# Reordering the tail of the input-projection phase: value transposes, first decay logits and modulation rows moved around the last projection step

A Trainium2 kernel in raw Bass, reviewed for correctness before it was run.

## The reference

~~~python
import jax, jax.numpy as jnp
from jax import lax
import numpy as np
D_MODEL = 1024
BATCH = 1
SEQ = 128
DEPTH = 1
DEC_BATCH = 1
DEC_SEQ = 512
PAST_LEN = 128
GRID_W = 64
HEAD_DIM = 64
N_Q_HEADS = 8
N_KV_HEADS = 2
GQA_GROUP = N_Q_HEADS // N_KV_HEADS
D_ATTN = N_Q_HEADS * HEAD_DIM
D_KV = N_KV_HEADS * HEAD_DIM
RWKV_HEAD = 64
N_RWKV_HEADS = 8
D_RWKV = N_RWKV_HEADS * RWKV_HEAD
DECAY_LORA = 32
AAA_LORA = 32
GATE_LORA = 96
D_RWKV_IN = 3 * D_RWKV + 2 * DECAY_LORA + 2 * AAA_LORA + GATE_LORA
D_IN = D_ATTN + 2 * D_KV + D_RWKV_IN
D_MIX = D_ATTN + D_RWKV
RWKV_SPLITS = [D_RWKV, 2 * D_RWKV, 3 * D_RWKV, 3 * D_RWKV + 2 * DECAY_LORA, 3 * D_RWKV + 2 * DECAY_LORA + 2 * AAA_LORA]
N_GROUPS = 4
EXPERTS_PER_GROUP = 4
N_EXPERTS = N_GROUPS * EXPERTS_PER_GROUP
TOP_K_FINE = 2
D_EXPERT = 512
Q_BLOCK = 128
ROPE_THETA = 10000.0
NORM_EPS = 1e-6
GN_EPS = 64e-5
DECAY_SCALE = 0.6065306597
kernel_name = 'hymba_gqa_rwkv7_hmoe_diffusion_step'
def rms_norm(x, g):
    xf = x.astype(jnp.float32)
    y = xf * lax.rsqrt(jnp.mean(xf * xf, axis=-1, keepdims=True) + NORM_EPS)
    return (y * g.astype(jnp.float32)).astype(x.dtype)
def modulate(x, g, shift, scale):
    return rms_norm(x, g) * (1 + scale[:, None, :]) + shift[:, None, :]
def rope_2d(x, row, col):
    half = HEAD_DIM // 2
    inv = ROPE_THETA ** (-jnp.arange(0, half, 2, dtype=jnp.float32) / half)
    def rot(xa, pos):
        ang = pos.astype(jnp.float32)[:, None] * inv[None, :]
        cos, sin = jnp.cos(ang), jnp.sin(ang)
        x1, x2 = jnp.split(xa.astype(jnp.float32), 2, axis=-1)
        return jnp.concatenate([x1 * cos - x2 * sin, x1 * sin + x2 * cos], axis=-1)
    return jnp.concatenate([rot(x[..., :half], row), rot(x[..., half:], col)], axis=-1).astype(x.dtype)
def block_attention(q, k, v):
    B, Hk, G, Tq, hd = q.shape
    nb = Tq // Q_BLOCK
    qb = jnp.moveaxis(q.reshape(B, Hk, G, nb, Q_BLOCK, hd), 3, 0)
    scale = HEAD_DIM ** -0.5
    def one(qblk):
        s = jnp.einsum('bkgqd,bksd->bkgqs', qblk, k).astype(jnp.float32) * scale
        p = jax.nn.softmax(s, axis=-1).astype(v.dtype)
        return jnp.einsum('bkgqs,bksd->bkgqd', p, v)
    ob = lax.map(one, qb)
    return jnp.moveaxis(ob, 0, 3).reshape(B, Hk, G, Tq, hd)
def centred_shift(p, mu):
    zero = jnp.zeros_like(p[:, :1])
    prev = jnp.concatenate([zero, p[:, :-1]], axis=1)
    nxt = jnp.concatenate([p[:, 1:], zero], axis=1)
    return p + mu[0] * (prev - p) + mu[1] * (nxt - p)
def rwkv7_scan(r, w, k, v, kk, b, s0, reverse):
    def step(S, inp):
        r_t, w_t, k_t, v_t, kk_t, b_t = inp
        sa = jnp.einsum('bhvk,bhk->bhv', S, kk_t)
        S = S * w_t[:, :, None, :] - sa[..., None] * b_t[:, :, None, :] + v_t[..., None] * k_t[:, :, None, :]
        return S, jnp.einsum('bhvk,bhk->bhv', S, r_t)
    xs = tuple(jnp.moveaxis(a, 1, 0) for a in (r, w, k, v, kk, b))
    S, y = lax.scan(step, s0, xs, reverse=reverse)
    return jnp.moveaxis(y, 0, 1), S
def rwkv7_group(rw, lp, ctx_state):
    B, T, _ = rw.shape
    f32 = jnp.float32
    hd = lambda t: t.reshape(B, T, N_RWKV_HEADS, RWKV_HEAD)
    rw = centred_shift(rw, lp['mu_shift'])
    r, k, v, wd, ad, gd = jnp.split(rw, RWKV_SPLITS, axis=-1)
    decay_logit = lp['w0'] + jnp.einsum('btzl,zlc->btzc', jnp.tanh(wd.reshape(B, T, 2, DECAY_LORA)), lp['w_lora_up'])
    decay = jnp.exp(-DECAY_SCALE * jax.nn.sigmoid(decay_logit.astype(f32)))
    a = jax.nn.sigmoid((lp['a0'] + jnp.einsum('btzl,zlc->btzc', ad.reshape(B, T, 2, AAA_LORA), lp['a_lora_up'])).astype(f32))
    g = jnp.einsum('btl,lc->btc', jax.nn.sigmoid(gd), lp['g_lora_up']).astype(f32)
    r, k, v = r.astype(f32), k.astype(f32), v.astype(f32)
    kk = hd(k * lp['k_k'].astype(f32))
    kk = (kk * lax.rsqrt(jnp.sum(kk * kk, axis=-1, keepdims=True) + 1e-12)).reshape(B, T, D_RWKV)
    k_dir = k[:, :, None, :] * (1.0 + (a - 1.0) * lp['k_a'].astype(f32))
    b_dir = kk[:, :, None, :] * a
    if ctx_state is None:
        s0 = jnp.zeros((B, 2, N_RWKV_HEADS, RWKV_HEAD, RWKV_HEAD), f32)
    else:
        s0 = ctx_state.astype(f32)
    y_f, s_f = rwkv7_scan(hd(r), hd(decay[:, :, 0]), hd(k_dir[:, :, 0]), hd(v), hd(kk), hd(b_dir[:, :, 0]), s0[:, 0], False)
    y_b, s_b = rwkv7_scan(hd(r), hd(decay[:, :, 1]), hd(k_dir[:, :, 1]), hd(v), hd(kk), hd(b_dir[:, :, 1]), s0[:, 1], True)
    y = y_f + y_b
    mean = jnp.mean(y, axis=-1, keepdims=True)
    var = jnp.mean(jnp.square(y - mean), axis=-1, keepdims=True)
    y = ((y - mean) * lax.rsqrt(var + GN_EPS)).reshape(B, T, D_RWKV) * lp['ln_x_g'].astype(f32) + lp['ln_x_b'].astype(f32)
    bonus = jnp.sum(hd(r * k) * lp['r_k'].astype(f32), axis=-1, keepdims=True) * hd(v)
    y = (y + bonus.reshape(B, T, D_RWKV)) * g
    return y.astype(rw.dtype), jnp.stack([s_f, s_b], axis=1)
def token_mixer(h, lp, row, col, ctx_k, ctx_v, ctx_state):
    B, T, _ = h.shape
    proj = jnp.einsum('btd,de->bte', h, lp['w_in'])
    q, k, v, rw = jnp.split(proj, [D_ATTN, D_ATTN + D_KV, D_ATTN + 2 * D_KV], axis=-1)
    q = rms_norm(q.reshape(B, T, N_Q_HEADS, HEAD_DIM), lp['q_norm_g']).transpose(0, 2, 1, 3)
    k = rms_norm(k.reshape(B, T, N_KV_HEADS, HEAD_DIM), lp['k_norm_g'])
    v = v.reshape(B, T, N_KV_HEADS, HEAD_DIM)
    if ctx_k is None:
        keys, vals = k.transpose(0, 2, 1, 3), v.transpose(0, 2, 1, 3)
    else:
        q = rope_2d(q, row, col)
        keys = jnp.concatenate([rope_2d(k.transpose(0, 2, 1, 3), row, col), ctx_k.astype(k.dtype).transpose(0, 2, 1, 3)], axis=2)
        vals = jnp.concatenate([v.transpose(0, 2, 1, 3), ctx_v.astype(v.dtype).transpose(0, 2, 1, 3)], axis=2)
    o = block_attention(q.reshape(B, N_KV_HEADS, GQA_GROUP, T, HEAD_DIM), keys, vals)
    attn_out = o.reshape(B, N_Q_HEADS, T, HEAD_DIM).transpose(0, 2, 1, 3).reshape(B, T, D_ATTN)
    rwkv_out, state = rwkv7_group(rw, lp, ctx_state)
    out = jnp.einsum('btc,cd->btd', jnp.concatenate([attn_out, rwkv_out], axis=-1), lp['w_out'])
    return out, (k, v, state)
def hier_moe(h, lp):
    B, T, D = h.shape
    f32 = jnp.float32
    x = h.reshape(B * T, D)
    lc = jnp.einsum('nd,dg->ng', x, lp['router_c']).astype(f32) + lp['router_c_b'].astype(f32)
    pc = jax.nn.softmax(lc, axis=-1)
    g_idx = jnp.argmax(lc, axis=-1)
    g_hot = jax.nn.one_hot(g_idx, N_GROUPS, dtype=f32)
    g_w = jnp.sum(pc * g_hot, axis=-1, keepdims=True)
    lf = (jnp.einsum('nd,de->ne', x, lp['router_f']).astype(f32) + lp['router_f_b'].astype(f32)).reshape(-1, N_GROUPS, EXPERTS_PER_GROUP)
    lf_sel = jnp.einsum('nge,ng->ne', lf, g_hot)
    top_w, top_i = lax.top_k(jax.nn.softmax(lf_sel, axis=-1), TOP_K_FINE)
    top_w = top_w / jnp.sum(top_w, axis=-1, keepdims=True)
    expert_id = g_idx[:, None] * EXPERTS_PER_GROUP + top_i
    combine = jnp.sum(jax.nn.one_hot(expert_id, N_EXPERTS, dtype=f32) * (g_w * top_w)[..., None], axis=1)
    out = jnp.zeros_like(x)
    for e in range(N_EXPERTS):
        hid = jax.nn.silu(x @ lp['exp_gate'][e]) * (x @ lp['exp_up'][e])
        out = out + combine[:, e:e + 1].astype(x.dtype) * (hid @ lp['exp_down'][e])
    return out.reshape(B, T, D)
def trunk_layer(x, cond, lp, row, col, ctx_k, ctx_v, ctx_state):
    mod = jnp.einsum('bd,de->be', jax.nn.silu(cond), lp['w_mod']) + lp['b_mod']
    sh1, sc1, g1, sh2, sc2, g2 = jnp.split(mod, 6, axis=-1)
    mix, ctx_out = token_mixer(modulate(x, lp['norm1_g'], sh1, sc1), lp, row, col, ctx_k, ctx_v, ctx_state)
    x = x + g1[:, None, :] * mix
    x = x + g2[:, None, :] * hier_moe(modulate(x, lp['norm2_g'], sh2, sc2), lp)
    return x, ctx_out
def setup_inputs(seed: int = 0) -> dict:
    key = jax.random.key(seed)
    ks = iter(jax.random.split(key, 48))
    f32 = jnp.float32
    nrm = lambda shape, s: jax.random.normal(next(ks), shape, f32) * s
    D, L = D_MODEL, DEPTH
    return {
        'x_prompt': nrm((BATCH, SEQ, D), 1.0),
        'x_sample': nrm((DEC_BATCH, DEC_SEQ, D), 1.0),
        'cache_k': nrm((DEC_BATCH, L, PAST_LEN, N_KV_HEADS, HEAD_DIM), 1.0),
        'cache_v': nrm((DEC_BATCH, L, PAST_LEN, N_KV_HEADS, HEAD_DIM), 1.0),
        'state_rwkv': nrm((DEC_BATCH, L, 2, N_RWKV_HEADS, RWKV_HEAD, RWKV_HEAD), 0.3),
        'c': nrm((DEC_BATCH, D), 1.0),
        'c_ctx': nrm((D,), 1.0),
        'w_mod': nrm((L, D, 6 * D), D ** -0.5),
        'b_mod': nrm((L, 6 * D), 0.02),
        'norm1_g': 1.0 + nrm((L, D), 0.02),
        'norm2_g': 1.0 + nrm((L, D), 0.02),
        'w_in': nrm((L, D, D_IN), D ** -0.5),
        'mu_shift': jax.random.uniform(next(ks), (L, 2, D_RWKV_IN), f32, 0.0, 0.5),
        'q_norm_g': 1.0 + nrm((L, HEAD_DIM), 0.02),
        'k_norm_g': 1.0 + nrm((L, HEAD_DIM), 0.02),
        'w0': nrm((L, 2, D_RWKV), 0.5),
        'w_lora_up': nrm((L, 2, DECAY_LORA, D_RWKV), DECAY_LORA ** -0.5),
        'a0': nrm((L, 2, D_RWKV), 0.5),
        'a_lora_up': nrm((L, 2, AAA_LORA, D_RWKV), AAA_LORA ** -0.5),
        'g_lora_up': nrm((L, GATE_LORA, D_RWKV), GATE_LORA ** -0.5),
        'k_k': 0.85 + nrm((L, D_RWKV), 0.02),
        'k_a': 1.0 + nrm((L, D_RWKV), 0.02),
        'r_k': nrm((L, N_RWKV_HEADS, RWKV_HEAD), 0.1),
        'ln_x_g': 1.0 + nrm((L, D_RWKV), 0.02),
        'ln_x_b': nrm((L, D_RWKV), 0.02),
        'w_out': nrm((L, D_MIX, D), D_MIX ** -0.5),
        'router_c': nrm((L, D, N_GROUPS), D ** -0.5),
        'router_c_b': nrm((L, N_GROUPS), 0.01),
        'router_f': nrm((L, D, N_EXPERTS), D ** -0.5),
        'router_f_b': nrm((L, N_EXPERTS), 0.01),
        'exp_gate': nrm((L, N_EXPERTS, D, D_EXPERT), D ** -0.5),
        'exp_up': nrm((L, N_EXPERTS, D, D_EXPERT), D ** -0.5),
        'exp_down': nrm((L, N_EXPERTS, D_EXPERT, D), D_EXPERT ** -0.5),
    }
def reference(x_prompt, x_sample, cache_k, cache_v, state_rwkv, c, c_ctx, w_mod, b_mod, norm1_g, norm2_g, w_in, mu_shift, q_norm_g, k_norm_g, w0, w_lora_up, a0, a_lora_up, g_lora_up, k_k, k_a, r_k, ln_x_g, ln_x_b, w_out, router_c, router_c_b, router_f, router_f_b, exp_gate, exp_up, exp_down):
    rows = x_sample.shape[1] // GRID_W
    row = jnp.repeat(jnp.arange(rows, dtype=jnp.int32), GRID_W)
    col = jnp.tile(jnp.arange(GRID_W, dtype=jnp.int32), rows)
    cond_ctx = c_ctx[None, :]
    y_prompt, y_sample = x_prompt, x_sample
    ks, vs, ss = [], [], []
    for l in range(DEPTH):
        lp = dict(w_mod=w_mod[l], b_mod=b_mod[l], norm1_g=norm1_g[l], norm2_g=norm2_g[l], w_in=w_in[l],
                  mu_shift=mu_shift[l], q_norm_g=q_norm_g[l], k_norm_g=k_norm_g[l], w0=w0[l], w_lora_up=w_lora_up[l],
                  a0=a0[l], a_lora_up=a_lora_up[l], g_lora_up=g_lora_up[l], k_k=k_k[l], k_a=k_a[l], r_k=r_k[l],
                  ln_x_g=ln_x_g[l], ln_x_b=ln_x_b[l], w_out=w_out[l], router_c=router_c[l], router_c_b=router_c_b[l],
                  router_f=router_f[l], router_f_b=router_f_b[l], exp_gate=exp_gate[l], exp_up=exp_up[l], exp_down=exp_down[l])
        y_prompt, (k_l, v_l, s_l) = trunk_layer(y_prompt, cond_ctx, lp, None, None, None, None, None)
        ks.append(k_l)
        vs.append(v_l)
        ss.append(s_l)
        y_sample, _ = trunk_layer(y_sample, c, lp, row, col, cache_k[:, l], cache_v[:, l], state_rwkv[:, l])
    new_cache_k = jnp.stack(ks, axis=1)
    new_cache_v = jnp.stack(vs, axis=1)
    new_state_rwkv = jnp.stack(ss, axis=1)
    return (y_prompt, y_sample, new_cache_k, new_cache_v, new_state_rwkv)
_drawn_inputs = setup_inputs
def setup_inputs(seed=0):
    import zlib
    import numpy as np
    out = dict(_drawn_inputs(seed))
    spreads = {}
    factors = {'state_rwkv': 4.462,
     'q_norm_g': 8.0,
     'k_norm_g': 8.276,
     'k_k': 3.271,
     'ln_x_g': 34.895,
     'ln_x_b': 37.06,
     'router_c_b': 28.974,
     'router_f_b': 78.778,
     'cache_k': 8.0,
     'cache_v': 8.0,
     'norm2_g': 4.031}
    for name, (base, spread) in spreads.items():
        noise = np.random.default_rng([zlib.crc32(name.encode()), seed]).standard_normal(out[name].shape)
        drawn = base * np.exp(spread * noise) if base else spread * noise
        out[name] = __import__('jax').numpy.asarray(drawn.astype(out[name].dtype))
    for name, factor in factors.items():
        out[name] = (out[name] * factor).astype(out[name].dtype)
    return out
~~~

## The kernel before

This version passed the check below.

Parts that the change does not touch are left out, as marked.

~~~python
from contextlib import ExitStack
import numpy as np
import concourse.bass as bass
from concourse import mybir
F32 = mybir.dt.float32
I32 = mybir.dt.int32
ACT = mybir.ActivationFunctionType
ALU = mybir.AluOpType
AX = mybir.AxisListType
P = 128
D = 1024
KT = D // P
T_CTX, T_LAT = 128, 512
T = T_CTX + T_LAT
NTT = T // P
HD = 64
NQ, NKV = 8, 2
D_ATTN = NQ * HD
D_KV = NKV * HD
D_QKV = D_ATTN + 2 * D_KV
PAST = 128
D_RWKV = 512
NC4 = D_RWKV // P
LORA_IN = 128
GATE_LORA = 96
NET = 14
C = 64
NCH = T // C
DS = 0.6065306597
NG, EPG, NE = 4, 4, 16
FE = 512
QROWS = 32
CAPQ = (4, 3, 5, 2, 2, 4, 2, 2, 4, 3, 3, 3, 3, 4, 2, 2)
FIXED = (1, 0)
STORED = sum(CAPQ) // 4 - 2
RANK_OF = (14, 15, 0, 8, 9, 1, 10, 11, 2, 4, 5, 6, 7, 3, 12, 13)
NR = sum(CAPQ) // 4
NOV = 12
SPARE_ROW = NE * T
EPS = 1e-6
GN_EPS = 64e-5
GRID_W = 64
BIG = 3.0e38
_CONST = {}
def _const_cols():
    at = 0
    for name, n in (("ident", P), ("sel", 2 * P), ("istack", C), ("upto", 2 * P), ("blockones", P),
                    ("spare", P), ("eye32", 32), ("eye16", 256),
                    ("rope_c", 4 * HD), ("rope_s", 4 * HD), ("nsel", 40), ("bsel", NTT * P),
                    ("ones", P), ("stricttri", P), ("prio", 4), ("tile_iota", NE), ("expert_row", NE),
                    ("tie", NE), ("rank_of", NE), ("cap_rows", NE), ("out_row", NE), ("gain_rows", 1)):
        _CONST[name] = (at, n)
        at += n
# ... lines 54 to 56 left out
NCONST = _const_cols()
EARLY_CONST = 3 * P
def const_table():
# ... lines 60 to 67 left out
    put("ones", np.ones((P, P)))
    put("gain_rows", np.isin(q % 4, (0, 1)))
    same = half[:, None] == half[None]
    put("blockones", same)
# ... lines 72 to 118 left out
def build(nc, x_prompt, x_sample, cache_k, cache_v, state_rwkv, c, c_ctx, w_mod, b_mod, norm1_g, norm2_g, w_in,
# ... lines 120 to 123 left out
    with ctx:
        phase_sems = []
        def sem(name):
            one = nc.alloc_semaphore(name)
# ... lines 128 to 130 left out
        arena = ctx.enter_context(nc.sbuf_tensor("arena", [P, 53000], F32))
        ps = ctx.enter_context(nc.psum_tensor("ps", [P, 8, 512], F32))
# ... lines 133 to 158 left out
        nsel, bsel, sel = cst("nsel"), cst("bsel", NTT, P), cst("sel", 2, P)
        mu = take(2, NET)
        mu_c0 = take(NET)
        a0v = take(2, NC4)
        kkv, kav, ka1v, rkv, lngv, lnbv = (take(NC4) for _ in range(6))
        gq, gk = take(HD), take(HD)
        LORA_AT = top[0]
# ... lines 166 to 176 left out
        COND_AT = top[0]
        cond32 = take(KT, 35)
        vcache = take(P)
        back_i = ctx.enter_context(nc.sbuf_tensor("back_i", [P, 2 * NTT], I32))
        slot_i = ctx.enter_context(nc.sbuf_tensor("slot_i", [P, 2 * NTT], I32))
        plan_i = ctx.enter_context(nc.sbuf_tensor("plan_i", [P, 2 * NE], I32))
        over_i = ctx.enter_context(nc.sbuf_tensor("over_i", [P, 1 + 2 * NOV], I32))
        CB = top[0]
        rws = view(CB, NET, T)
        qk = view(CB + NET * T, NTT, D_ATTN + D_KV)
        vv = view(CB + NET * T + NTT * (D_ATTN + D_KV), NTT, D_KV)
        R = CB + NET * T + NTT * D_QKV
        attn_d = nc.dram_tensor("attn_scratch", (P, NC4 * T), F32, kind="Internal").ap()
        bonus_d = nc.dram_tensor("bonus_scratch", (P, NC4 * T), F32, kind="Internal").ap()
        xg_d = nc.dram_tensor("gathered_tokens", (SPARE_ROW + P, D), F32, kind="Internal").ap()
        yg_d = nc.dram_tensor("expert_outputs", (NR * P, D), F32, kind="Internal").ap()
        mod_d = nc.dram_tensor("mod_scratch", (2, 4 * D), F32, kind="Internal").ap()
        MIX_SUMS_END = R + 4 * T + T + PAST + 8 * NC4 * T + 2 * NTT * D_RWKV + 24 * P + T + 120
# ... lines 195 to 202 left out
        modrow = view(at, 2, 512); at += 1024
        brow2 = view(at, 2, 512); at += 1024
        junk = htmp
        kcache = view(at, P); at += P
        ztile = view(LORA_AT + D_RWKV, 512)
        z_set, z_done = sem("ztile_set"), nc.alloc_semaphore("zero_done")
        ZERO_BEHIND = {6: range(0, 7), 7: (7,), 8: (8,), 9: (9,), 10: (10,)}
        ZERO_LATE = range(11, NE)
# ... lines 211 to 214 left out
        E_ORDER = [12, 13] + list(range(4, 12)) + list(range(4))
        RW_ORDER = [3, 1, 2, 0]
# ... lines 217 to 224 left out
        ORDER_MOD = (2, 3, 0, 1)
        def chunk_of(what):
            kind, j = what
            if kind in ("mod", "mod2"):
                at_j = 512 * (ORDER_MOD[j] if kind == "mod" else MOD1 + j)
                return w_mod[0][:, at_j:at_j + 512].rearrange("(p k) n -> p k n", k=KT), 512
            lo, hi = ((0, 512), (512, 768))[j] if kind == "qkv" else (768 + 512 * j, min(768 + 512 * (j + 1), 2528))
            return w_in[0][:, lo:hi].rearrange("(k p) n -> p k n", p=P), hi - lo
        def slot_of(what):
            return slots[what]
# ... lines 235 to 239 left out
        cond_zero, cond_ready, cond_sig = sem("cond_zero"), sem("cond_ready"), sem("cond_sig")
        mod_cp, gain_ok, mod2_mm, mod2_cp, red_mm, row_ok, row_tmp = (sem(n) for n in (
            "mod_copied", "gain_ok", "mod2_mm", "mod2_copied", "mod2_red_mm", "mod2_row_ok", "mod2_row_tmp"))
        ld_brow, st_row = [sem("ld_brow0"), sem("ld_brow1")], [sem("st_row0"), sem("st_row1")]
        ld_g2, g2_ones = sem("ld_g2row"), sem("g2row_ones")
        ld_x = [sem(f"ld_x_{tt}") for tt in range(NTT)]
        mu_ready = sem("mu_ready")
        modrow_mm, modrow_ok, bc_mm, bc_ok = sem("modrow_mm"), sem("modrow_ok"), sem("bc_mm"), sem("bc_ok")
        ld_bg, ld_cond = sem("ld_bg"), sem("ld_cond")
        ssq_ok, var_ok, std_ok, h_ok, hT_mm, hT_ok = (sem(n) for n in ("ssq_ok", "var_ok", "std_ok", "h_ok", "hT_mm", "hT_ok"))
        qkv_mm, q_ok, kv_ok, rw_mm, raw_ok, shift_ok = (sem(n) for n in ("qkv_mm", "q_ok", "kv_ok", "rw_mm", "raw_ok", "shift_ok"))
        st_cv, raw_zero = sem("st_cv"), sem("raw_zero")
        dve1, act1, pool1 = sem("dve1"), sem("act1"), sem("pool1")
        bmod2 = view(CB + NET * T, 4, 512)
        g1bc = view(CB + NET * T + 2048, D)
        at = max(at, MIX_SUMS_END)
        mrow2 = view(at, 2, 512); at += 1024
        g2row = view(R + 4608, 512)
        gain_rows = cst("gain_rows")
        lora_in, gate_in = rws[:, 12, :], rws[:, 13, :]
        lw_in = view(CB + NET * T + NCH * NC4 * C, T)
        ksq = view(R + NTT * D + 640, NC4, T)
        rk40 = view(LORA_AT + 3 * D_RWKV, P)
        ksq_ok, n_mm, n_ok, nstd_ok, rec_ok, tanh_ok, ones_row = (sem(n) for n in (
            "ksq_ok", "n_mm", "n_ok", "nstd_ok", "rec_ok", "tanh_ok", "ones_row"))
        qT, kT = view(R, 4, T), view(R + 4 * T, T + PAST)
        rot1, rot2 = [htmp.rearrange("p a n -> p (a n)")[:, 640 * i:640 * i + 640] for i in range(2)]
        qn = view(R + NTT * D, NTT, 640)
        sq = qn
        hss, hrs = view(R + NTT * D + 3200, NTT, 10), view(R + NTT * D + 3250, NTT, 10)
        sq_ok, hss_ok, hstd_ok, qn_ok, kc_out, tq_mm, tq_ok = (sem(n) for n in (
            "sq_ok", "hss_ok", "hstd_ok", "qn_ok", "kc_out", "tq_mm", "tq_ok"))
        assert at <= 53000, at
        vt = view(CB + NET * T, NTT, 2, NC4, C)
        vt_mm, vt_ok, wl_mm = sem("vt_mm"), sem("vt_ok"), sem("wl_mm")
        COPY_AT = {9: 0, 12: 1}
        ROW_AT = {10: 0, 13: 1}
        def col(v):
            return v.rearrange("(t p) -> p t", p=P)
        small = [
            (mu[:, 0, 0:13], col(mu_shift[0, 0, 0:13 * P])), (mu[:, 1, 0:13], col(mu_shift[0, 1, 0:13 * P])),
            (mu[0:96, 0, 13:14], mu_shift[0, 0, 13 * P:].rearrange("(p a) -> p a", a=1)),
            (mu[0:96, 1, 13:14], mu_shift[0, 1, 13 * P:].rearrange("(p a) -> p a", a=1)),
            (kkv, col(k_k[0])), (kav, col(k_a[0])), (rkv, col(r_k[0].rearrange("h k -> (h k)"))),
            (lngv, col(ln_x_g[0])), (lnbv, col(ln_x_b[0])),
            (gq, q_norm_g[0].partition_broadcast(P)), (gk, k_norm_g[0].partition_broadcast(P)),
            (glora[0:GATE_LORA, :], g_lora_up[0]),
            (router[:, :, 0:NG], router_c[0].rearrange("(k p) n -> p k n", p=P)),
            (router[:, :, NG:], router_f[0].rearrange("(k p) n -> p k n", p=P)),
            (rbias[:, 0:NG], router_c_b[0].partition_broadcast(P)),
            (rbias[:, NG:], router_f_b[0].partition_broadcast(P)),
            (kcache, cache_k[0, 0].rearrange("s h d -> s (h d)")),
            (vcache, cache_v[0, 0].rearrange("s h d -> s (h d)")),
        ]
        for z in range(2):
            small += [(a0v[:, z, :], col(a0[0, z]))]
        def decay_logits(pe, tt):
            if tt == 0:
                pe.wait_ge(tanh_ok, 3)
# ... lines 299 to 304 left out
        TOKENS_AFTER = {1: (0,), 4: (1,), 5: (2, 3, 4)}
        with nc.Block() as block:
            @block.sync
            def _(sp):
# ... lines 309 to 334 left out
                for g in range(2):
                    sp.wait_ge(row_ok, g + 1)
                    for cc in range(2):
                        sp.dma_start(mod_d[cc, 2048 * g:2048 * (g + 1)].rearrange("(j n) -> j n", n=512),
                                     mrow2[4 * cc:4 * cc + 4, g, :]).then_inc(st_row[g], 16)
                sp.wait_ge(st_cv, 16)
                sp.wait_ge(kc_out, 16)
            @block.gpsimd
            def _(pool):
# ... lines 344 to 354 left out
                for g in range(2):
                    for cc in range(2):
                        pool.dma_start(brow2[4 * cc:4 * cc + 4, g, :], b_mod[0, 2048 * (1 + g):2048 * (2 + g)].rearrange(
                            "(j n) -> j n", n=512)).then_inc(ld_brow[g], 16)
                pool.wait_ge(h_ok, NTT)
                pool.memset(g2row[0:8, :], 1.0).then_inc(g2_ones, 1)
                pool.wait_ge(g2_ones, 1)
                for cc in range(2):
                    pool.dma_start(g2row[4 * cc:4 * cc + 2, :], norm2_g[0].rearrange("(j n) -> j n", n=512)).then_inc(ld_g2, 16)
            @block.scalar
            def _(act):
# ... lines 366 to 408 left out
                act.wait_ge(q_ok, NTT)
                act.activation(sq, qk, ACT.Square).then_inc(sq_ok, 1)
                act.wait_ge(hss_ok, 1)
                act.activation(hrs, hss, ACT.Sqrt).then_inc(hstd_ok, 1)
                def qk_turned(tt):
                    act.wait_ge(tq_mm, tt + 1)
                    if tt == 0:
                        act.activation(kT[:, T:T + PAST], ps[:, 6, P:2 * P], ACT.Copy)
                    act.activation(kT[:, tt * P:(tt + 1) * P], ps[:, 6, 0:P], ACT.Copy)
                    act.activation(qT[:, :, tt * P:(tt + 1) * P], ps[:, 7, :].rearrange("p (j t) -> p j t", t=P),
                                   ACT.Copy).then_inc(tq_ok, 1)
                act.wait_ge(ld_small, 16 * (len(small) + 8))
                act.wait_ge(raw_zero, 1)
                for n, e in enumerate(E_ORDER):
                    m = P if e < NET - 1 else GATE_LORA
                    u = n % 2
                    act.wait_ge(rw_mm, n + 1)
                    if n >= 2:
                        act.wait_ge(shift_ok, n - 1)
                    if n == 0:
                        act.wait_ge(mu_ready, 1)
                    act.activation(raw[0:m, u, 1:129], ps[0:m, 2 + u, 0:T_CTX], ACT.Copy)
                    act.activation(raw[0:m, u, 130:642], ps[0:m, u, :], ACT.Copy)
                    act.activation(rws[0:m, e, 0:T_CTX], ps[0:m, 2 + u, 0:T_CTX], ACT.Copy, scale=mu_c0[0:m, e:e + 1])
                    act.activation(rws[0:m, e, T_CTX:], ps[0:m, u, :], ACT.Copy, scale=mu_c0[0:m, e:e + 1]).then_inc(raw_ok, 1)
                    if 1 <= n <= NTT:
                        qk_turned(n - 1)
                    if n in COPY_AT:
                        g = COPY_AT[n]
                        act.wait_ge(mod2_mm, 4 * g + 4)
                        act.activation(modrow[:, g, :], ps[:, 4 + g, :], ACT.Copy).then_inc(mod2_cp, 1)
                    if n == 7:
                        act.wait_ge(qn_ok, NTT)
                        act.wait_ge(shift_ok, 2)
                        act.activation(gate_in[0:GATE_LORA, :], gate_in[0:GATE_LORA, :], ACT.Sigmoid)
                        for z in range(2):
                            act.activation(lw_in[64 * z:64 * z + 32, :], lora_in[32 * z:32 * z + 32, :], ACT.Tanh).then_inc(tanh_ok, 1)
                        act.wait_ge(tanh_ok, 2)
                        act.activation(lora_in[0:64, :], lora_in[64:128, :], ACT.Copy).then_inc(tanh_ok, 1)
                    if n == 10:
                        act.wait_ge(shift_ok, 10)
                        act.wait_ge(tq_mm, NTT)
                        for c4 in range(NC4):
                            act.activation(ksq[:, c4, :], rws[:, 4 + c4, :], ACT.Square, scale=kkv[:, c4:c4 + 1]).then_inc(ksq_ok, 1)
                    if n == 12:
                        act.wait_ge(n_ok, 1)
                        act.activation(rk40, rk40, ACT.Sqrt).then_inc(nstd_ok, 1)
                for tt in range(NTT):
                    act.wait_ge(vt_mm, tt + 1)
                    act.activation(vt[:, tt].rearrange("q p j n -> q j p n"), ps[:, 2 * (tt % 2), :].rearrange("q (j p n) -> q j p n", j=NC4, p=2),
                                   ACT.Copy).then_inc(vt_ok, 1)
            @block.vector
            def _(dve):
                ch = Chain(dve, dve1)
                dve.wait_ge(cond_sig, 1)
                dve.wait_ge(cond_zero, 1)
                dve.tensor_tensor(cond32[:, :, 3:8:4].rearrange("p k i -> p i k"), cond[:, 1], cond[:, 0], ALU.mult).then_inc(cond_ready, 1)
                dve.wait_ge(ld_bg, 16 * 5)
                def biased(j):
                    dve.wait_ge(mod_cp, j + 1)
                    row = modrow[0:5, j % 2, :]
                    dve.tensor_tensor(row, row, bmod2[0:5, j, :], ALU.add).then_inc(modrow_ok, 1)
                biased(0)
                biased(1)
                for j in range(2):
                    for cc in range(2):
# ... lines 475 to 479 left out
                def scaled(tt):
# ... lines 481 to 484 left out
                    dve.wait_ge(std_ok, tt + 1)
                    ch(dve.reciprocal(rstd[:, one], rstd[:, one]))
                    ch(dve.scalar_tensor_tensor(xs[:, tt, :], xs[:, tt, :], rstd[:, one], gain1[:, cc, :],
                                                ALU.mult, ALU.mult))
# ... lines 489 to 512 left out
                for z in range(2):
                    for m, lo, hi in ((P, 0, NET - 1), (GATE_LORA, NET - 1, NET)):
                        ins = dve.tensor_tensor(mu_c0[0:m, lo:hi], mu_c0[0:m, lo:hi], mu[0:m, z, lo:hi], ALU.subtract)
                        ch(ins) if z == 0 or lo == 0 else ins.then_inc(mu_ready, 1)
                ch(dve.tensor_scalar(ka1v, kav, -1.0, 1.0, ALU.mult, ALU.add))
                ch(dve.tensor_scalar(gq, gq, HD ** -0.5, None, ALU.mult))
# ... lines 519 to 521 left out
                dve.wait_ge(hstd_ok, 1)
                ch(dve.reciprocal(hrs, hrs))
                def turned_heads(tt):
                    x = qn[:, tt, :]
# ... lines 526 to 538 left out
                    cosb = rope_c[:, tt - 1, :].unsqueeze(1).to_broadcast([P, 10, HD])
                    dve.tensor_tensor(r1, xh, cosb, ALU.mult)
                    x4 = x.rearrange("p (h a d) -> p h a d", a=4, d=16)
                    o4 = rot2.rearrange("p (h a d) -> p h a d", a=4, d=16)
                    s4 = rope_s[:, tt - 1, :].rearrange("p (a d) -> p a d", a=4)
                    for k in range(4):
                        ins = dve.tensor_tensor(o4[:, :, k, :], x4[:, :, k ^ 1, :],
                                                s4[:, k, :].unsqueeze(1).to_broadcast([P, 10, 16]), ALU.mult)
                    ch(ins)
                    r2 = rot2.rearrange("p (h d) -> p h d", d=HD)
                    for g in range(2):
                        dve.tensor_tensor(q_out[:, g], r1[:, 4 * g:4 * g + 4], r2[:, 4 * g:4 * g + 4], ALU.add)
                    dve.tensor_tensor(xh[:, 8:10], r1[:, 8:10], r2[:, 8:10], ALU.add).then_inc(qn_ok, 1)
                    dve.wait_ge(qn_ok, tt + 1)
                for n, e in enumerate(E_ORDER):
                    m = P if e < NET - 1 else GATE_LORA
                    dve.wait_ge(raw_ok, n + 1)
                    r_, o = raw[0:m, n % 2, :], rws[0:m, e, :]
                    for k, off in ((0, 0), (1, 2)):
                        for (a, b), base in (((0, T_CTX), 0), ((T_CTX, T), T_CTX + 1)):
                            ins = dve.scalar_tensor_tensor(o[:, a:b], r_[:, base + off:base + off + b - a],
                                                           mu[0:m, k, e:e + 1], o[:, a:b], ALU.mult, ALU.add)
                            if k == 1 and a:
                                ins.then_inc(shift_ok, 1)
                            else:
                                ch(ins)
                    if n < NTT:
                        turned_heads(n)
                    if n == NTT:
                        for z in range(2):
                            dve.memset(lw_in[64 * z + 32:64 * z + 33, :], 1.0).then_inc(ones_row, 1)
                    if n == 11:
                        dve.wait_ge(n_mm, 1)
                        dve.tensor_scalar(rk40, ps[:, 7, 0:P], 1e-12, None, ALU.add).then_inc(n_ok, 1)
                    if n in ROW_AT:
                        g = ROW_AT[n]
                        row = mrow2[0:8, g, :]
                        dve.wait_ge(red_mm, g + 1)
                        dve.wait_ge(ld_brow[g], 32)
                        if g == 0:
                            dve.tensor_tensor(row, ps[0:8, 6, :], brow2[0:8, g, :], ALU.add).then_inc(row_ok, 1)
                        else:
                            dve.wait_ge(ld_g2, 32)
                            dve.scalar_tensor_tensor(row, ps[0:8, 6, :], gain_rows[0:8, :], brow2[0:8, g, :], ALU.add, ALU.add).then_inc(row_tmp, 1)
                            dve.wait_ge(row_tmp, 1)
                            dve.tensor_tensor(row, row, g2row[0:8, :], ALU.mult).then_inc(row_ok, 1)
                    if n == 13:
                        dve.wait_ge(nstd_ok, 1)
                        dve.reciprocal(rk40, rk40).then_inc(rec_ok, 1)
            @block.tensor
            def _(pe):
                def four_columns(bank, what, row=0, first=True, last=True):
                    pe.wait_ge(ld_ring[slot_of(what)], landed(what))
                    for k in range(KT):
                        g = k % 4
                        mm = pe.matmul(ps[32 * g:32 * g + 32, bank, :], cond32[:, k, 3 - row:35 - row], ring[:, slot_of(what), k, :],
                                       start=(first and k < 4), stop=(last and k >= 4))
                    return mm
                def spread_rows(j):
                    pe.wait_ge(modrow_ok, j + 1)
                    for cc in range(2):
                        if j >= 2:
                            pe.wait_ge(gain_ok, 2 * (j - 2) + cc + 1)
                        pe.matmul(ps[:, 4 + 2 * (j % 2) + cc, :], sel[:, cc, :], modrow[:, j % 2, :], start=True, stop=True).then_inc(bc_mm, 1)
# ... lines 603 to 632 left out
                for tt in range(NTT):
# ... lines 634 to 636 left out
                    q_project(tt, 1)
                def reduce_rows(g):
                    pe.wait_ge(mod2_cp, g + 1)
                    pe.wait_ge(ld_const2, 16)
                    if g:
                        pe.wait_ge(row_ok, g)
                    else:
                        pe.wait_ge(tq_ok, NTT)
                    pe.matmul(ps[0:8, 6, :], eye32[:, 0:8], modrow[:, g, :], start=True, stop=True).then_inc(red_mm, 1)
                def mod2(J):
                    four_columns(4 + J // 4, ("mod2", J), J % 4, J % 4 == 0, J % 4 == 3).then_inc(mod2_mm, 1)
                def turn_values(tt):
                    if tt >= 2:
                        pe.wait_ge(vt_ok, tt - 1)
                    for j in range(NC4):
                        mm = pe.transpose(ps[:, 2 * (tt % 2), j * P:(j + 1) * P], rws[:, 8 + j, tt * P:(tt + 1) * P], ident)
                    mm.then_inc(vt_mm, 1)
                def norms():
                    pe.wait_ge(ld_const2, 16)
# ... lines 656 to 669 left out
                        pe.wait_ge(tq_ok, tt)
                    pe.wait_ge(qn_ok, tt + 1)
                    pe.transpose(ps[:, 6, 0:P], qn[:, tt, 512:640], ident)
                    for j in range(4):
                        mm = pe.transpose(ps[:, 7, j * P:(j + 1) * P], qn[:, tt, j * P:(j + 1) * P], ident)
                    mm.then_inc(tq_mm, 1)
                for n, e in enumerate(E_ORDER):
                    what = ("rw", e // 4)
                    if n in (0, 2, 6, 10):
                        pe.wait_ge(ld_ring[slot_of(what)], landed(what))
                    m = P if e < NET - 1 else GATE_LORA
                    u = n % 2
                    if n >= 2:
                        pe.wait_ge(raw_ok, n - 1)
                    for lo, hi, b in ((T_CTX, T, u), (0, T_CTX, 2 + u)):
                        for k in range(KT):
                            mm = pe.matmul(ps[0:m, b, 0:hi - lo], ring[:, slot_of(what), k, (e % 4) * P:(e % 4) * P + m],
                                           hT[:, k, lo:hi], start=(k == 0), stop=(k == KT - 1))
                    mm.then_inc(rw_mm, 1)
                    if 1 <= n <= NTT:
                        turn_heads(n - 1)
                    if n == 11:
                        norms()
                    if n in ROW_AT:
                        reduce_rows(ROW_AT[n])
                    for J in MOD2_AT.get(n, ()):
                        mod2(J)
                pe.wait_ge(raw_ok, 13)
                pe.wait_ge(shift_ok, 10)
                for tt in range(NTT):
                    turn_values(tt)
                pe.wait_ge(mod2_cp, 2)
                decay_logits(pe, 0)
        CHM = R + 4 * T + T + PAST
        chm = view(CHM, 2, NCH, NC4, 4, C)
        at = CHM + 8 * NC4 * T
        sigT = view(at, 2, NTT, D_RWKV)
        prob_c, probT_c = view(at, 2, 4, P), view(at + 8 * P, 2, 4, P); at += 2 * NTT * D_RWKV
        probT = view(at, 2, 2, 6, P); at += 2 * 2 * 6 * P
        t_ei = [view(at, T), lw_in]; at += T
        t_rk = [t_ei[0], probT.rearrange("p a g y t -> p (a g y t)")[:, 0:T]]
        negmax, rsum, rinv = view(at, 40), view(at + 40, 40), view(at + 80, 40); at += 120
        zrow = view(53000 - 512, 512)
        assert at <= 53000 - 512, at
        attnT = [view(_CONST["rope_c"][0], 4, P), rws[:, 12, 0:4 * P].rearrange("p (j t) -> p j t", t=P)]
        prob = view(LORA_AT, 2, 640)
        A_, R_, B_, K_ = range(4)
        def side_of(z, j):
            return z ^ (j % 2)
        def place_of(z, k, j):
            return 5 - k if side_of(z, j) and k >= B_ else k
        z_again = sem("zrow_set")
        (rk_ok, bo_mm, bo_ok, kkb_mm, kk_ok, sigw_ok,
# ... lines 723 to 728 left out
        st_aT, st_last = [sem("st_attn0"), sem("st_attn1")], nc.alloc_semaphore("st_attn_last")
        NLAT = NTT - 1
# ... lines 731 to 754 left out
        N_CTX = T_CTX // C
        STEPS = NCH
        NHEAD = 2 * NC4
# ... lines 758 to 782 left out
        def solve(dve, ch, lo, hi):
            O = diagonal(Of)
            for i in range(lo, hi):
                pr = prod[:, :, 0:i, 0:i]
                column = Msf.rearrange("p (b x) -> p b x", b=2)[:, :, i:32 * i:32]
# ... lines 788 to 791 left out
        SOLVE_END = CB + 3648
        assert SOLVE_END <= CB + 8 * T
        Mx, Msf, Of, prod = view(MX0, 32, 32), view(MS0, 2 * 528), view(OF0, 2 * 528), view(PROD0, 2, 16, 16)
        EARLY = 13
        first_mm, first_out, ld_mask = sem("first_diag_mm"), sem("first_diag_ok"), sem("ld_mask")
        ROUND = ((0, 1, 2), (3, 4))
        PV = 6
        with nc.Block() as block:
# ... lines 800 to 817 left out
            def _(pe):
# ... lines 819 to 825 left out
                def spread_norm(c4):
                    if c4 == 0:
                        pe.wait_ge(rec_ok, 1)
                        pe.wait_ge(vt_ok, NTT)
                    else:
                        pe.wait_ge(kk_ok, c4)
                    for tt in range(NTT):
                        mm = pe.matmul(ps[:, tt // 4, (tt % 4) * P:(tt % 4 + 1) * P], bsel[32 * c4:32 * c4 + 32, tt],
                                       rk40[32 * c4:32 * c4 + 32, :], start=True, stop=True)
                    mm.then_inc(kkb_mm, 1)
                def rate_logits(c4):
# ... lines 837 to 895 left out
                def values(i):
# ... lines 897 to 904 left out
                    mm.then_inc(pv_mm, 1)
                decay_logits(pe, 1)
                bonus_sums(0)
                spread_norm(0)
                for c4 in range(1, NC4):
                    if c4 > 1:
                        decay_logits(pe, c4)
                    bonus_sums(c4)
                    spread_norm(c4)
                decay_logits(pe, 4)
                for c4 in range(NC4):
                    rate_logits(c4)
# ... lines 917 to 948 left out
            def _(act):
# ... lines 950 to 962 left out
                def exps(n, p):
                    c4, z = n // 2, 1 - n % 2
                    act.wait_ge(cs_mm, 2 * n + p + 1)
                    if n >= 2 and p == 0:
                        act.wait_ge(ops_done, n - 1)
                    last = C - 1 if z == 0 else 0
                    lo, hi = 2 * ROUND[p][0], 2 * ROUND[p][-1] + 2
                    sums = ps[:, 7, 0:(hi - lo) * C].rearrange("p (c t) -> p c t", t=C)
                    act.activation(part(z, R_, c4)[:, lo:hi], sums, ACT.Exp, scale=-DS)
                    act.activation(pc_all[:, z, c4, lo:hi], sums[:, :, last], ACT.Exp, scale=-DS)
                    act.activation(by_chunk(t_ei[n % 2])[:, lo:hi], sums, ACT.Exp, scale=DS).then_inc(exps_ok, 1)
                def ctx_exps(g):
                    act.wait_ge(cmax_ok, g + 1)
# ... lines 976 to 1040 left out
            def _(dve):
# ... lines 1042 to 1046 left out
                def bonus(c4):
                    if c4 == 0:
                        dve.wait_ge(vt_mm, NTT)
                    dve.wait_ge(bo_mm, c4 + 1)
                    v_ = halves(rws[:, 8 + c4, :])
# ... lines 1052 to 1055 left out
                def product(n, k):
                    c4, z = n // 2, 1 - n % 2
                    kk, ei = part(0, A_, c4), by_chunk(t_ei[n % 2])
                    R__, B__, K__, A__ = (part(z, i, c4) for i in (R_, B_, K_, A_))
# ... lines 1060 to 1092 left out
                def inverted(i):
                    dve.wait_ge(exp_ok, 2 * i + 2)
                    dve.reciprocal(rinv[:, 2 * i:2 * i + 2], rsum[:, 2 * i:2 * i + 2]).then_inc(inv_ok, 1)
                def divided(i):
                    L, j = PAIRS2[i]
                    if j == 0 and L >= 2:
                        dve.wait_ge(st_aT[L % 2], 16 * (L // 2))
                    dve.wait_ge(pv_mm, i + 1)
# ... lines 1101 to 1130 left out
                dve.wait_ge(cexp_ok, 8)
                ch(dve.reciprocal(rinv[:, 32:40], rsum[:, 32:40]))
                dve.tensor_tensor(prob_c.rearrange("p g j t -> p (g j) t"), prob_c.rearrange("p g j t -> p (g j) t"),
                                  rinv[:, 32:40].unsqueeze(2).to_broadcast([P, 8, P]), ALU.mult).then_inc(cnorm_ok, 1)
# ... lines 1135 to 1142 left out
        YACC = CHM + 8 * NC4 * T
        yacc = view(YACC, NCH, NC4, C)
        ytok = view(YACC, NTT, NHEAD, C)
        zones = [[SOLVE_END, CB + 12 * T], [CB + NET * T + NCH * NC4 * C, R], [R, CHM],
                 [YACC + NCH * NC4 * C, 53000], [LORA_AT, LORA_AT + 4 * D_RWKV]]
        def place_tile(*shape):
# ... lines 1149 to 1154 left out
        G = [place_tile(2, 2 * NC4, 2 * C) for _ in range(2)]
        KB = [place_tile(2, NC4, P) for _ in range(2)]
        UV = [place_tile(2, NHEAD, C) for _ in range(2)]
# ... lines 1158 to 1179 left out
        BINNER, BINV, BRHS, BSN, BY, BDIAG = 2, 3, 4, 5, 7, 0
        def last_step(z, c_):
            return [s for s in range(STEPS) if chunk_at(z, s) == c_][0]
        def steps_until(z, lo, hi):
            return 1 + max(last_step(z, c_) for c_ in range(lo, hi))
        def visited(z, s):
            return last_step(1 - z, chunk_at(z, s)) < s
# ... lines 1187 to 1203 left out
        GROUPS = ((0, 1, 2, 3), (4, 5, 6, 7), (8, 9))
        FIRST = (0, 1)
        FOUR_QUADRANTS = [(p * NC4 + 2 * jj + jh, z, 2 * jj + jh) for jj in range(2) for p in range(2) for jh in range(2) for z in range(2)]
        CHUNK = 4 * NC4 * C
# ... lines 1208 to 1226 left out
        with nc.Block() as block:
            @block.sync
            def _(sp):
                assert steps_until(1, 0, 2) <= 2 and steps_until(0, 0, 4) <= 4
                assert steps_until(1, 7, NCH) <= 6 and steps_until(1, 4, 7) <= 8
                for s in range(2, STEPS):
                    sp.wait_ge(y_mm, s)
# ... lines 1234 to 1236 left out
                    for k, done in enumerate((d1_mm, l5_mm, d2_mm)):
                        if s in (3, 7, 9) and k:
                            continue
                        sp.wait_ge(done, s + 1)
# ... lines 1241 to 1246 left out
                        else:
                            a4 = k if s in (6, 8) else 3
                            if s == 8 and k == 0:
                                sp.wait_ge(st_last, 32)
                            to, src, got = (bonus2, bonus_d, ld_bo) if s < 8 else (attnX, attn_d, ld_at)
# ... lines 1252 to 1259 left out
            def _(pool):
                for s in range(STEPS):
# ... lines 1262 to 1266 left out
                    for w in range(2):
                        for jh in range(2):
                            c_ = chunk_at(w ^ jh, s)
                            heads = rows(vt, c_ % 2)[:, c_ // 2].rearrange("q p j n -> q (p j) n")
                            pool.tensor_copy(rows(u, 1 - w)[:, w, jh::2], heads[:, jh::2]).then_inc(ld_v[s % 2], 1)
                            pool.wait_ge(ld_v[s % 2], 4 * (s // 2) + 2 * w + jh + 1)
# ... lines 1273 to 1281 left out
            def _(pe):
# ... lines 1283 to 1293 left out
                def inner(s):
# ... lines 1295 to 1298 left out
                    for p in range(2):
                        for j in range(NC4):
                            h = p * NC4 + j
                            for z in range(2):
                                X = (T1 if z == 0 else T2)[g % 2]
# ... lines 1304 to 1309 left out
                def inverse(s):
                    g, e = s // 4, s % 4
                    pe.wait_ge(z4_ok, s + 1)
                    for p in range(2):
                        for j in range(NC4):
                            h = p * NC4 + j
                            for z in range(2):
                                XT = (T2 if z == 0 else T1)[g % 2]
# ... lines 1318 to 1498 left out
            def _(dve):
# ... lines 1500 to 1504 left out
                def turn_back(g, half):
                    if half == 0 and g == 1:
                        dve.wait_ge(so_mm, 1)
                    if half == 0 and g >= 2:
# ... lines 1509 to 1581 left out
        HALF = NC4 * T
        rwT, yn = view(CB, NC4, T), view(CB + HALF, NCH, NC4, C)
        catT = [attnX, rwT]
        WOUT = CHM
        h2 = [view(P + D, D), view(P, D), view(CB + HALF + 2 * D, D), view(CB + HALF + D, D), view(CB + HALF, D)]
        XS = 53000 - NTT * D
        xs2 = view(XS, NTT, D)
        gate2 = view(XS - 2 * D, 2, D)
        RING, PIECE = XS - 2 * D - 9 * KT * FE, KT * FE
# ... lines 1591 to 1612 left out
        SEGS = [[] for _ in range(NR)]
        FIRST_ROUND, LAST_ROUND = [], []
# ... lines 1615 to 1666 left out
        BATCHES = ((0, 2), (2, 4), (4, NTT))
# ... lines 1668 to 2084 left out
        OSLOT = 2
# ... lines 2086 to 2108 left out
        YB = ((Y0, Y0 + 1), (HT, 7))
# ... lines 2110 to 2124 left out
        with nc.Block() as block:
# ... lines 2126 to 2315 left out
            def _(act):
# ... lines 2317 to 2362 left out
                with act.If(more > 0):
                    act.wait_ge(y7, 2 * NTT)
                    with act.Fori(0, NOV) as j:
                        with act.If(j < more):
                            row = act.value_load(over_i[0:1, bass.ds(j + 1 + NOV, 1)], min_val=0, max_val=SPARE_ROW)
                            act.dma_start(xg[0], xg_d[bass.ds(row, P), :]).then_inc(o_rows, 16)
                            act.wait_ge(o_xt, j + 1)
                            act.activation(xgT, ps[:, XT0:XT0 + 2, :].rearrange("p b (k t) -> p (b k) t", t=P), ACT.Copy).then_inc(o_xo, 1)
# ... lines 2371 to 2540 left out
_INS = ['x_prompt', 'x_sample', 'cache_k', 'cache_v', 'state_rwkv', 'c', 'c_ctx', 'w_mod', 'b_mod', 'norm1_g',
# ... lines 2542 to 2544 left out
_OUTS = [((1, T_CTX, D), 'float32'), ((1, T_LAT, D), 'float32'), ((1, 1, T_CTX, NKV, HD), 'float32'),
         ((1, 1, T_CTX, NKV, HD), 'float32'), ((1, 1, 2, 8, HD, HD), 'float32')]
def kernel(**inputs):
# ... lines 2548 to 2553 left out
    for name in _INS + ['consts']:
        a = const_table() if name == 'consts' else _np.ascontiguousarray(inputs[name])
        arrays[f"in_{name}_dram"] = a
        args.append(nc.dram_tensor(f"in_{name}_dram", a.shape, _mybir.dt.from_np(a.dtype), kind="ExternalInput").ap())
    for i, (shape, dtype) in enumerate(_OUTS):
        dt = _mybir.dt.from_np(_np.dtype(dtype))
        args.append(nc.dram_tensor(f"out_{i}_dram", shape, dt, kind="ExternalOutput").ap())
# ... lines 2561 to 2564 left out
~~~

## The change

The last projection step (n = 13) is split in two. After its latent half, TensorE runs the second modulation-row reduction, the five value transposes and the first decay logits, then finishes the context half. ScalarE evacuates the transposed values before the last raw copies, and VectorE does its second row and the norm reciprocal before the last shift. The aim is to shorten the serial tail of the phase by filling gaps on all three engines.

~~~diff
--- before.py
+++ after.py
@@ -272,9 +272,9 @@
         assert at <= 53000, at
         vt = view(CB + NET * T, NTT, 2, NC4, C)
         vt_mm, vt_ok, wl_mm = sem("vt_mm"), sem("vt_ok"), sem("wl_mm")
         COPY_AT = {9: 0, 12: 1}
-        ROW_AT = {10: 0, 13: 1}
+        ROW_AHEAD = {11: 0, 13: 1}
         def col(v):
             return v.rearrange("(t p) -> p t", p=P)
         small = [
             (mu[:, 0, 0:13], col(mu_shift[0, 0, 0:13 * P])), (mu[:, 1, 0:13], col(mu_shift[0, 1, 0:13 * P])),
@@ -420,8 +420,13 @@
                 act.wait_ge(ld_small, 16 * (len(small) + 8))
                 act.wait_ge(raw_zero, 1)
                 for n, e in enumerate(E_ORDER):
                     m = P if e < NET - 1 else GATE_LORA
+                    if n == NET - 1:
+                        for tt in range(NTT):
+                            act.wait_ge(vt_mm, tt + 1)
+                            act.activation(vt[:, tt].rearrange("q p j n -> q j p n"), ps[:, 2 * (tt % 2), :].rearrange("q (j p n) -> q j p n", j=NC4, p=2),
+                                           ACT.Copy).then_inc(vt_ok, 1)
                     u = n % 2
                     act.wait_ge(rw_mm, n + 1)
                     if n >= 2:
                         act.wait_ge(shift_ok, n - 1)
@@ -452,12 +457,8 @@
                             act.activation(ksq[:, c4, :], rws[:, 4 + c4, :], ACT.Square, scale=kkv[:, c4:c4 + 1]).then_inc(ksq_ok, 1)
                     if n == 12:
                         act.wait_ge(n_ok, 1)
                         act.activation(rk40, rk40, ACT.Sqrt).then_inc(nstd_ok, 1)
-                for tt in range(NTT):
-                    act.wait_ge(vt_mm, tt + 1)
-                    act.activation(vt[:, tt].rearrange("q p j n -> q j p n"), ps[:, 2 * (tt % 2), :].rearrange("q (j p n) -> q j p n", j=NC4, p=2),
-                                   ACT.Copy).then_inc(vt_ok, 1)
             @block.vector
             def _(dve):
                 ch = Chain(dve, dve1)
                 dve.wait_ge(cond_sig, 1)
@@ -550,8 +551,23 @@
                         dve.tensor_tensor(q_out[:, g], r1[:, 4 * g:4 * g + 4], r2[:, 4 * g:4 * g + 4], ALU.add)
                     dve.tensor_tensor(xh[:, 8:10], r1[:, 8:10], r2[:, 8:10], ALU.add).then_inc(qn_ok, 1)
                     dve.wait_ge(qn_ok, tt + 1)
                 for n, e in enumerate(E_ORDER):
+                    if n in ROW_AHEAD:
+                        g = ROW_AHEAD[n]
+                        row = mrow2[0:8, g, :]
+                        dve.wait_ge(red_mm, g + 1)
+                        dve.wait_ge(ld_brow[g], 32)
+                        if g == 0:
+                            dve.tensor_tensor(row, ps[0:8, 6, :], brow2[0:8, g, :], ALU.add).then_inc(row_ok, 1)
+                        else:
+                            dve.wait_ge(ld_g2, 32)
+                            dve.scalar_tensor_tensor(row, ps[0:8, 6, :], gain_rows[0:8, :], brow2[0:8, g, :], ALU.add, ALU.add).then_inc(row_tmp, 1)
+                            dve.wait_ge(row_tmp, 1)
+                            dve.tensor_tensor(row, row, g2row[0:8, :], ALU.mult).then_inc(row_ok, 1)
+                    if n == 13:
+                        dve.wait_ge(nstd_ok, 1)
+                        dve.reciprocal(rk40, rk40).then_inc(rec_ok, 1)
                     m = P if e < NET - 1 else GATE_LORA
                     dve.wait_ge(raw_ok, n + 1)
                     r_, o = raw[0:m, n % 2, :], rws[0:m, e, :]
                     for k, off in ((0, 0), (1, 2)):
@@ -569,23 +585,8 @@
                             dve.memset(lw_in[64 * z + 32:64 * z + 33, :], 1.0).then_inc(ones_row, 1)
                     if n == 11:
                         dve.wait_ge(n_mm, 1)
                         dve.tensor_scalar(rk40, ps[:, 7, 0:P], 1e-12, None, ALU.add).then_inc(n_ok, 1)
-                    if n in ROW_AT:
-                        g = ROW_AT[n]
-                        row = mrow2[0:8, g, :]
-                        dve.wait_ge(red_mm, g + 1)
-                        dve.wait_ge(ld_brow[g], 32)
-                        if g == 0:
-                            dve.tensor_tensor(row, ps[0:8, 6, :], brow2[0:8, g, :], ALU.add).then_inc(row_ok, 1)
-                        else:
-                            dve.wait_ge(ld_g2, 32)
-                            dve.scalar_tensor_tensor(row, ps[0:8, 6, :], gain_rows[0:8, :], brow2[0:8, g, :], ALU.add, ALU.add).then_inc(row_tmp, 1)
-                            dve.wait_ge(row_tmp, 1)
-                            dve.tensor_tensor(row, row, g2row[0:8, :], ALU.mult).then_inc(row_ok, 1)
-                    if n == 13:
-                        dve.wait_ge(nstd_ok, 1)
-                        dve.reciprocal(rk40, rk40).then_inc(rec_ok, 1)
             @block.tensor
             def _(pe):
                 def four_columns(bank, what, row=0, first=True, last=True):
                     pe.wait_ge(ld_ring[slot_of(what)], landed(what))
@@ -681,26 +682,27 @@
                     u = n % 2
                     if n >= 2:
                         pe.wait_ge(raw_ok, n - 1)
                     for lo, hi, b in ((T_CTX, T, u), (0, T_CTX, 2 + u)):
+                        if n == NET - 1 and lo == 0:
+                            reduce_rows(1)
+                            pe.wait_ge(raw_ok, 13)
+                            pe.wait_ge(shift_ok, 10)
+                            for tt in range(NTT):
+                                turn_values(tt)
+                            decay_logits(pe, 0)
                         for k in range(KT):
                             mm = pe.matmul(ps[0:m, b, 0:hi - lo], ring[:, slot_of(what), k, (e % 4) * P:(e % 4) * P + m],
                                            hT[:, k, lo:hi], start=(k == 0), stop=(k == KT - 1))
                     mm.then_inc(rw_mm, 1)
                     if 1 <= n <= NTT:
                         turn_heads(n - 1)
                     if n == 11:
                         norms()
-                    if n in ROW_AT:
-                        reduce_rows(ROW_AT[n])
+                    if n == 10:
+                        reduce_rows(0)
                     for J in MOD2_AT.get(n, ()):
                         mod2(J)
-                pe.wait_ge(raw_ok, 13)
-                pe.wait_ge(shift_ok, 10)
-                for tt in range(NTT):
-                    turn_values(tt)
-                pe.wait_ge(mod2_cp, 2)
-                decay_logits(pe, 0)
         CHM = R + 4 * T + T + PAST
         chm = view(CHM, 2, NCH, NC4, 4, C)
         at = CHM + 8 * NC4 * T
         sigT = view(at, 2, NTT, D_RWKV)
~~~

## The check

The check is the build for the chip, then a run in the instruction-level simulator with its race detector on. The run must end, and the outputs must be finite and agree with the reference within bounds. The ways it can end:

A. it passes
B. a data race: two accesses to the same memory (SBUF, PSUM or DRAM) that nothing orders, a PSUM bank conflict among them
C. a semaphore race: a wait that different increments can meet, or an increment or clear that is not ordered with a wait and can change what the wait sees
D. deadlock or hang: instructions wait on each other for ever, whether the build finds the cycle, the simulator stops, or the run times out
E. NaN or inf turns up in an output or on the way
F. wrong values: finite, but they differ from the reference by more than the check allows
G. a read of memory that was never written or still holds another tile's data, or an access out of bounds
H. the build refuses the kernel: no space, an operand or instruction that the hardware rules do not allow, or a check of the builder such as low-precision accumulation
I. the chip stops the program with an error

## The review, before the run

`E_ORDER` has 14 entries, so `n == NET - 1` is n = 13, with e = 3 and u = 1. That step's projection banks are 1 (latent) and 3 (context).

**PSUM in the split step.**
- Bank 1's group ends with `stop=(k == KT - 1)` before the inserted work. Its reader waits for `rw_mm` 14, which the last context matmul still increments. The inserted helpers keep their own `mm`.
- Transposes write banks 0, 2, 0, 2, 0. Their previous readers are the n = 12 copies, covered by `pe.wait_ge(raw_ok, 13)`.
- Reuse of banks 0 and 2 is covered by `pe.wait_ge(vt_ok, tt - 1)`.
- Bank 3 was last read at n = 11. The step's opening wait, `raw_ok` >= 12, covers it.
- `reduce_rows(1)` writes bank 6 after `row_ok` 1, when VectorE has read row 0.
- The removed `pe.wait_ge(mod2_cp, 2)` guarded the decay logits against banks 4 and 5. `reduce_rows(1)` performs the same wait (`g + 1` = 2) earlier in the same stream.

**Deadlock, traced.**
- TensorE inside n = 13 needs `mod2_cp` 2 and `raw_ok` 13, both from ScalarE n = 12. It also needs `row_ok` 1 from VectorE before its n = 11 shift, and `shift_ok` 10.
- ScalarE n = 12 needs `mod2_mm` 8 and `n_ok`. The last `mod2` cannot sit at n = 13, or the old order would already have hung in `reduce_rows`. `n_ok` comes from VectorE n = 11 after `norms()`.
- ScalarE then serves `vt_mm` 1 to 5 before it waits for `rw_mm` 14, so the `vt_ok` waits in `turn_values` are met.
- VectorE at n = 13 waits for `red_mm` 2, issued before the transposes, and `nstd_ok` from ScalarE n = 12. Only then does it wait for `raw_ok` 14. No cycle.
- `ROW_AHEAD[11]` is the same point in the VectorE stream as the old end of n = 10.

**Counts.** `vt_mm` and `vt_ok` reach 5, `rw_mm`, `raw_ok` and `shift_ok` 14, `red_mm` and `row_ok` 2, `rec_ok` 1, as before. Each has one incrementing engine, so no wait can be met by a stranger.

**SBUF.**
- `vt` covers 2560 words of the old `qk` region. ScalarE passed `qn_ok` NTT at n = 7, so `qk` is dead. `lw_in` begins exactly at word 2560, after `vt`.
- `raw` cannot overlap `vt`: previously the `vt` writes already ran beside VectorE's reads of `raw`.
- Transposed rows 8 to 11 are shifted at n = 6 to 9, which `shift_ok` 10 covers. `ones_row` (n = 5) is covered transitively, and `tanh_ok` 3 is waited for.
- `rk40`: `n_ok`, then sqrt, `nstd_ok`, reciprocal, `rec_ok` is unchanged.

**Least trusted place.** `spread_norm(0)` in the next block waits for `rec_ok` 1 and `vt_ok` NTT, then writes banks 0 and 1 (tt = 4 goes to bank 1). Formerly both signals followed ScalarE's last read of bank 1. Now both can come before it. The Trainium skill's PSUM page says such an overlap is a collision that the chip does not arbitrate.

Two things should still order it. `bonus_sums(0)` precedes it on TensorE and needs the r·k product. If VectorE makes that product, it comes after its n = 13 wait for `raw_ok` 14. The block boundary also appears to synchronise engines: SP ends the block by waiting for `st_cv` and `kc_out`, which makes sense only as a phase end. Neither is visible in full, so some risk stays.

The same boundary question applies to `wl_mm` 1, which now precedes the final reads of `hT` and `ring`. Its consumer, presumably ScalarE's sigmoid, is later in ScalarE's own stream than the `rw_mm` 14 wait, so overwriting that memory is ordered.

**Numerics and build.** Operands, shapes and arithmetic are unchanged; only positions move. `turn_values` and `reduce_rows` are defined before the loop.

Chances: A 88%, B 6%, C 1%, D 2%, E 0.5%, F 1%, G 0.5%, H 1%, I 0%.

Forecast: A

## The result

The version passed the check. It also gave the right result on a Trainium2 chip.

## Which parts matter

Each of these was run through the same check:

- the change without its part at lines 554 to 554 (from `m = P if e < NET - 1 else GATE_LORA`) of the kernel before: deadlocked ("DeadlockException: Deadlock detected! / simulate(): machine quiescent with 18 timeline(s) still parked — deadlock: /   core 0 I-108: parked on SemWait { wait: SyncWait { sync_type: semaphore, id: 116, ant_name: Some("mod2_row_ok"), wait_mode: sem_ge_imm, wait_value: Some(1), wait_reg: None }, receive_overhead_ns: 0 }")

## Why

The change puts three kinds of work between the halves of the last step on TensorE, so the risk is a wait cycle among three engines or a clobbered bank. The visible code closes the cycles traced below and the reuse of banks 0 to 3 and 6 inside this phase; the body of `decay_logits` is not fully printed.

**Value transposes against ScalarE.** At n = 13 TensorE waits in `turn_values` for tt = 2 on `pe.wait_ge(vt_ok, tt - 1)`, that is 1. The context half that raises `rw_mm` to 14 comes later in TensorE's order. ScalarE's evacuation loop, under `if n == NET - 1:`, now stands before `act.wait_ge(rw_mm, n + 1)`. It therefore raises `vt_ok` without needing that count. Left after the loop, ScalarE would wait for `rw_mm` 14 while TensorE, still ahead of that increment, waited for `vt_ok` 1: a hang (not run).

**Row reduction.** `reduce_rows(1)` waits for `mod2_cp` 2 and `row_ok` 1. ScalarE raises the first at n = 12, in the copy that stands before its `n_ok` wait. VectorE raises the second ahead of its n = 11 shift, the same point in its stream as the old end of n = 10. Had both rows slipped behind the n = 13 shift, VectorE would wait for `raw_ok` 14, ScalarE, not yet at that increment, for `vt_mm` 1, and TensorE, before issuing the transposes, for `row_ok` 1 (not run).

**VectorE before the last shift.** It waits for `red_mm` 2, which TensorE issues before the transposes. It then waits for `nstd_ok`, which ScalarE raises at the end of n = 12 after `n_ok` from VectorE's own n = 11. Both lie behind nothing that needs VectorE's n = 13 shift.

**Banks.** At n = 13, u is 1, so the projection uses banks 1 and 3. The transposes use banks 0 and 2 in turn, last read by ScalarE's n = 12 copies and guarded by `pe.wait_ge(raw_ok, 13)`. With an even last index the latent result would have sat in bank 0, unread, and the transposes would have overwritten it (not run).

**SBUF.** `vt` spans 5·2·4·64 = 2560 words, exactly up to `lw_in`. ScalarE passed `act.wait_ge(qn_ok, NTT)` at n = 7, before it writes `vt`. The transposed rows are shifted at n = 6 to 9, so `shift_ok` 10 covers them.

**The run with a part left out.** It drops the whole inserted VectorE block while its old copy stays deleted. Nothing then increments `row_ok`, and a wait for `mod2_row_ok` of 1 is parked. Two visible waits fit that value: SP's with g = 0 and TensorE's in `reduce_rows(1)`. The message does not say which one is I-108. The run proves that the rows need a producer. It does not test whether their new position is needed.

**Not settled.** In the next block `spread_norm(0)` writes bank 1 after `rec_ok` 1 and `vt_ok` NTT. Both can now arrive before ScalarE's last reads of bank 1. The race detector reported nothing, so something orders them in that run. Whether it is the block boundary or the work behind `bonus_sums(0)` is not shown.

## On a chip

This version also gave the right result on a Trainium2 chip, so little is left open for it. The Trainium skill's page "PSUM — Partial Sum Buffer" says that two engines in one bank and quadrant at once are not arbitrated, and that an overlap can return wrong data. One right run cannot prove that every timing keeps them apart; the ordering has to come from the semaphores, or from the block boundary if that synchronises the engines.

## The review in hindsight

The forecast was right. The deciding step was the deadlock trace by stream position: "ScalarE then serves `vt_mm` 1 to 5 before it waits for `rw_mm` 14", together with `row_ok` 1 being raised before VectorE's n = 11 shift. The argument that no `mod2` can sit at n = 13, because the earlier order would have hung, used the passing version as evidence and holds.

The step on bank 1 found a real change: two signals that used to follow ScalarE's last read no longer have to. Its support was weaker. That SP's final waits make sense only at a phase end is an inference, not an ordering. The review said that neither ordering was visible in full and gave B only 6%, which fits the clean race report. The runs do not show which of the two named orderings, if either, does the work.

## What to carry to other kernels

When work is moved inside a step, before the instruction that raises the step's count, find every engine that waits for that count, directly or through another engine's signal. Check that whichever of the moved work's own waits each of them answers, it answers earlier in its stream. Then list the later waits that relied on the old position: a signal that once implied a finished read may now come before it. A left-out run that removes a producer shows only that the producer is needed, not that its new place is.
